# A change to a kernel

A Trainium2 kernel in Tile. Each change is traced through the code before it is run; then its result is given, and at the end why.

## The inputs

From the reference program:

~~~python
D_MODEL = 1024
BATCH = 1
SEQ = 512
DEPTH = 1
D_BRANCH = 512
N_BRANCHES = 3
EPS = 1e-6
GMLP_CHUNK = 128
GMLP_GROUPS = 4
GMLP_GDIM = D_BRANCH // GMLP_GROUPS
GLA_HEADS = 4
GLA_DK = D_BRANCH // 2 // GLA_HEADS
GLA_DV = D_BRANCH // GLA_HEADS
GLA_GATE_RANK = 16
GLA_GATE_TAU = 16.0
GLA_CHUNK = 64
DSA_HEADS = 4
DSA_HDIM = D_BRANCH // DSA_HEADS
DSA_IDX_HEADS = 4
DSA_IDX_DIM = 64
DSA_QBLOCK = 128
DSA_TOPK_MAX = 256
N_BUCKETS = 32
MAX_DISTANCE = 128
N_GROUPS = 4
EXPERTS_PER_GROUP = 4
N_EXPERTS = N_GROUPS * EXPERTS_PER_GROUP
D_EXPERT = 256
TOPK_IN_GROUP = 2
IN_SIZES = (
    D_BRANCH, D_BRANCH,
    GLA_HEADS * GLA_DK, GLA_HEADS * GLA_DK,
    GLA_HEADS * GLA_DV, GLA_HEADS * GLA_DV,
    GLA_GATE_RANK,
    DSA_HEADS * DSA_HDIM, DSA_HEADS * DSA_HDIM, DSA_HEADS * DSA_HDIM,
    DSA_IDX_HEADS * DSA_IDX_DIM, DSA_IDX_DIM, DSA_IDX_HEADS,
    N_BRANCHES * D_MODEL,
)
N_IN = sum(IN_SIZES)
kernel_name = "hybrid_gmlp_gla_dsa_hier_moe"
~~~

The reference program's inputs, by name, type and shape:

~~~text
x: float32 [1, 512, 1024]
c: float32 [1, 1024]
w_mod: float32 [1, 1024, 6144]
b_mod: float32 [1, 6144]
g_norm1: float32 [1, 1024]
g_norm2: float32 [1, 1024]
w_in: float32 [1, 1024, 7508]
gmlp_ln_g: float32 [1, 512]
gmlp_ln_b: float32 [1, 512]
gmlp_w_s: float32 [1, 4, 128, 128]
gmlp_b_s: float32 [1, 4, 128]
gla_w_gate2: float32 [1, 16, 256]
gla_b_gate: float32 [1, 256]
gla_norm_g: float32 [1, 128]
dsa_qnorm_g: float32 [1, 128]
dsa_knorm_g: float32 [1, 128]
rel_bias: float32 [32, 4]
w_branch: float32 [1, 3, 512, 1024]
b_branch_gate: float32 [1, 3, 1024]
w_out: float32 [1, 1024, 1024]
w_group: float32 [1, 1024, 4]
b_group: float32 [1, 4]
w_router: float32 [1, 1024, 16]
b_router: float32 [1, 16]
w_exp_gate: float32 [1, 16, 1024, 256]
w_exp_up: float32 [1, 16, 1024, 256]
w_exp_down: float32 [1, 16, 256, 1024]
~~~

## The kernel

This version passes the check below. Parts that the changes do not touch are left out, as marked.

~~~python
import math
from contextlib import ExitStack
from types import SimpleNamespace
import numpy as np
import concourse.bass as bass
import concourse.tile as tile
from concourse import mybir
from concourse.bass import ds
from concourse._compat import with_exitstack
FT = mybir.dt.float32
FR = mybir.dt.float32r
I32 = mybir.dt.int32
AF = mybir.ActivationFunctionType
OP = mybir.AluOpType
AX = mybir.AxisListType
# ... lines 16 to 26 left out
COLS = {"au": 0, "av": 512, "gq": 1024, "gk": 1280, "gv": 1536, "gr": 2048, "lr": 2560, "dq": 2576,
        "dk": 3088, "dv": 3600, "iq": 4112, "ik": 4368, "iw": 4432, "ga": 4436}
TOK = [n + str(i) for n in ("gv", "gr", "av", "dq", "dk", "dv") for i in range(2)]
C_IOTA, C_TOK, C_KC, C_KT, C_KE, C_KO, C_LST = 0, 128, 132, 180, 228, 276, 324
C_END = 452
PRE = 4
# ... lines 33 to 48 left out
def constants():
# ... lines 50 to 82 left out
    oh = (np.arange(32)[:, None] == bucket[::-1][None, :]).astype(np.float32)
    return np.eye(128, dtype=np.float32), c, neg, oh, tl
def lay_out(a):
# ... lines 86 to 93 left out
    for n in TILES_T:
        if n == "sp":
            blocks[n] = sp
        else:
            c0 = COLS[n[:2]] + 128 * int(n[2:])
# ... lines 99 to 101 left out
    for n in TOK:
        c0 = COLS[n[:2]] + 256 * int(n[2:])
# ... lines 104 to 106 left out
    bm = f["b_mod"][0]
# ... lines 108 to 130 left out
PV_G1, PV_SH, PV_SC, PV_BG, PV_Q, PV_K, PV_C, PV_G2 = 0, 8, 16, 24, 48, 49, 50, 58
def bcast(ap, n, off=0, p=128):
    return bass.AP(tensor=ap.tensor, offset=ap.offset + off, ap=[[0, p], [1, n]])
# ... lines 134 to 142 left out
        for _, n, g in due:
# ... lines 144 to 151 left out
def trunk(ctx: ExitStack, tc: tile.TileContext, I, out, dbg=None):
# ... lines 153 to 157 left out
    V, A, G, T, SY = nc.vector, nc.scalar, nc.gpsimd, nc.tensor, nc.sync
    consts = ctx.enter_context(tc.tile_pool(name="consts", bufs=1))
    dram = ctx.enter_context(tc.tile_pool(name="dram", bufs=1, space=DRAM))
    pmm = ctx.enter_context(tc.tile_pool(name="pmm", bufs=3, space=PSUM))
    pms = ctx.enter_context(tc.tile_pool(name="pms", bufs=5, space=PSUM))
    sm = ctx.enter_context(tc.tile_pool(name="sm", bufs=2))
    ph1 = ExitStack()
    def pool(name, st=ph1, bufs=1, side="left"):
        return st.enter_context(tc.tile_pool(name=name, bufs=bufs, side=side, reuse_waits="tile"))
# ... lines 167 to 169 left out
    wps = ExitStack()
# ... lines 171 to 176 left out
    BUFS = {"Y": 2, "YB": 2, "MG": 2, "T1": 1, "T2": 1, "T3": 1, "E": 2}
    def bank(name="ms"):
        return (pmm if name == "mm" else pms).tile([128, 512], FT, name="bank_" + name)
    def sml(name="s"):
        return sp_.tile([128, 512], FT, name=name, tag="s")
    def big(tag, name, dt=FT, n=2048):
        return {"Y": mp, "YB": mp, "T1": bp, "T2": bp}.get(tag, bt_).tile([128, n], dt, name=name, tag=tag, bufs=BUFS[tag])
    def pair(tag, name):
        return [big(tag, name + x, FR).rearrange("p (k t) -> p k t", k=4) for x in "hl"]
    def mm3(o, l, r, first, last, order=((0, 0), (0, 1), (1, 0))):
# ... lines 187 to 192 left out
    def split(hi, lo, src, eng=None, scale=None):
        if scale is None:
            A.activation(hi, src, AF.Copy)
            (eng or V).tensor_tensor(lo, src, hi.bitcast(FT), OP.subtract)
        else:
            A.activation(hi, src, AF.Copy, scale=scale)
            V.scalar_tensor_tensor(lo, src, scale, hi.bitcast(FT), OP.mult, OP.subtract)
    ident = consts.tile([128, 128], FT, name="ident")
    pv = consts.tile([128, 66], FT, name="pv")
# ... lines 202 to 204 left out
    ones_c = consts.tile([128, 128], FR, name="ones_c")
# ... lines 206 to 223 left out
    def split_unit(raw, k, hl=None, eng=None):
# ... lines 225 to 235 left out
        {"V": V, "G": G}[eng].tensor_tensor(fu[i][1], first_raw[i], fu[i][0].bitcast(FT), OP.subtract)
# ... lines 237 to 261 left out
    def x_t(ti, dcs=range(7)):
# ... lines 263 to 302 left out
        {"V": V, "G": G}[eng].tensor_tensor(hT[1][:, dc], hf_.pop(dc), hT[0][:, dc].bitcast(FT), OP.subtract)
# ... lines 304 to 315 left out
        for _ in range(n):
# ... lines 317 to 348 left out
    mod_d = dram.tile([2, 1024], FT, name="mod_d")
    wv = Weave()
    R = SimpleNamespace()
# ... lines 352 to 354 left out
        for _ in range(min(n, len(bg))):
# ... lines 356 to 404 left out
    def job_m(name, evac, hl=None):
# ... lines 406 to 429 left out
    def indexer():
# ... lines 431 to 454 left out
        for ti in range(NT):
# ... lines 456 to 459 left out
        lst = []
        for ti in (1, 2, 3):
# ... lines 462 to 487 left out
        for r, _, f in sorted(lst, key=lambda a: (a[0], a[1])):
# ... lines 489 to 498 left out
        SY.dma_start(m_d, bass.AP(tensor=u_d.tensor, offset=u_d.offset, ap=[[0, 128], [640, 4], [1, 640]]))
    gqk_t = big("T1", "gqkT").rearrange("p (a h t) -> p a h t", a=2, h=2)
    st = {}
# ... lines 502 to 524 left out
    def gla():
        ghl, gv, sg, yb = st["ghl"], st["gv"], st["sg"], st["yb"]
        P = c1.tile([128, 2, 256], FT, name="P")
# ... lines 528 to 675 left out
    def gmlp_ln():
# ... lines 677 to 689 left out
        rv = sm.tile([128, 4], FT, name="lrs", bufs=1)
        for ti in range(NT):
# ... lines 692 to 696 left out
        for ti in range(NT):
# ... lines 698 to 814 left out
    def qk_norm(qr, nm, i, j):
        dst = st["qT" if nm == "dq" else "kT"]
        sq = sml("sq")
        qr4 = qr.rearrange("p (a c) -> p a c", a=4)
        G.tensor_tensor(sq, qr, qr, OP.mult)
# ... lines 820 to 822 left out
        V.tensor_reduce(s4, sq.rearrange("p (a c) -> p a c", a=4), AX.X, OP.add)
        rsqrt(r4, s4, 1.0 / 128, 4)
        V.tensor_tensor(qr4, qr4, r4[:, :, None].to_broadcast([128, 4, 128]), OP.mult)
# ... lines 826 to 831 left out
        if nm == "dq":
            A.activation(o, pi, AF.Copy, scale=gqk)
        else:
            A.activation(o, pi, AF.Copy)
    def mod_unit(hf, kt, q):
        def fn(raw):
            if (kt, q) == (0, 0):
                st["acc", hf] = big("E", "acc")
            st["accn", hf] = st.get(("accn", hf), 0) + 1
            acc = st["acc", hf]
            c = slice(1024 * q, 1024 * q + 1024)
# ... lines 843 to 847 left out
    def mod_rows(hf):
        while st.get(("accn", hf), 0) < 16:
            yield 1
        acc = st["acc", hf]
        o = st["mod", hf] = big("T3" if hf else "E", "modb")
        hl = []
        def halves(j):
# ... lines 855 to 857 left out
            h = [sp_.tile([128, 512], FR, name="acc" + x, tag="s") for x in "hl"]
            A.activation(h[0], c, AF.Copy)
            G.tensor_tensor(h[1], c, h[0].bitcast(FT), OP.subtract)
            hl.append(h)
# ... lines 862 to 864 left out
        for j in range(4):
            s = slice(j * 512, (j + 1) * 512)
            halves(j + 2)
            gain = hf == 1 and j < 2
            bm = acc[:, s] if gain else o[:, s]
            A.dma_start(bm, bcast(I["b_mod"], 512, off=2048 * (hf + 1) + j * 512))
            if gain:
                A.dma_start(o[:, s], bcast(I["g_norm2"], 512, off=512 * j))
            b = bank()
            for i in range(2):
                T.matmul(b, ones_c, hl[j][i], start=i == 0, stop=i == 1)
            yield 1
            V.tensor_tensor(bm, b, bm, OP.add)
# ... lines 878 to 889 stand in the diff
        V.tensor_copy(R.tok, tk[:, :, None].to_broadcast([128, 4, 4]))
        for i in (0, 3):
            G.tensor_copy(R.tw[:, :, :, i], tk[:, None, :].to_broadcast([128, 16, 4]))
# ... lines 893 to 899 stand in the diff
        t2 = sml("shr")
        V.tensor_reduce(t2[:, 0:27], t.rearrange("p k n -> p n k"), AX.X, OP.add)
        yield 2
        b = bank()
        T.matmul(b[:, 0:27], ones_c.bitcast(FT), t2[:, 0:27], start=True, stop=True)
        yield 1
        V.tensor_tensor(R.brb, R.brb, b[:, 0:27], OP.add)
    mods = [(hf, kt, q) for hf in (1, 0) for kt in range(8) for q in range(2)]
    def some_mods(n):
        for _ in range(min(n, len(mods))):
            m = mods.pop(0)
            job_a(*m, mod_unit(*m))
    for nm in ("dq", "dk"):
        for i in range(2):
            def ev(b, j, i=i, nm=nm):
                qr = sml("qr")
                A.activation(qr, b.rearrange("p t c -> p (t c)"), AF.Copy)
                wv.start(qk_norm(qr, nm, i, j), 1)
            job_m(f"{nm}{i}", ev)
            if (nm, i) == ("dk", 0):
                def f():
                    while not st.get("gla_done"):
# ... lines 922 to 926 left out
    for i in range(2):
        def ev(b, j, i=i):
            A.activation(st["dv"][:, 2 * j:2 * j + 2, i * 256:(i + 1) * 256], b, AF.Copy)
        job_m(f"dv{i}", ev)
        some_mods(MODS[2])
    def attend(h, ti):
        wd = 128 * (ti + 1)
        qT, kT, dv = st["qT"], st["kT"], st["dv"]
        if ti == 0:
            bt = sml("bt")
            SY.dma_start(bt, bass.AP(tensor=m_d.tensor, offset=m_d.offset + h * 640 + 127, ap=[[4 * 640 - 1, 128], [1, 512]]))
# ... lines 938 to 943 left out
        L = sml("L")
        V.scalar_tensor_tensor(L[:, 0:wd], b[:, 0:wd], 128 ** -0.5, bt[:, 384 - 128 * ti:512], OP.mult, OP.add)
        mx, nm, z, rz = [sm.tile([128, 1], FT, name=n, bufs=3) for n in ("mx", "nmx", "z", "rz")]
# ... lines 947 to 949 left out
        A.activation(L[:, 0:wd], L[:, 0:wd], AF.Exp, bias=nm, accum_out=z)
# ... lines 951 to 956 left out
        pT = sml("pT")
        A.activation(pT[:, 0:wd], pt[:, 0:wd], AF.Copy)
# ... lines 959 to 990 left out
    RAWS = ["E"] + ["X"] * 5 + ["MG", "MG", "T1", "T2"]
    NRAW = 2 * len(RAWS) + 2
    raws, ids, duo = {}, {}, {}
    wset = lambda e: e if e <= EX else e - 1
    EX, GL = 6, 13
# ... lines 996 to 1000 left out
    for e in range(16):
        nxt = [(e + 1, 0), (e + 1, 1)] if e < 15 else []
        SEQ += ([(e, 2), (e, 3)] + nxt if e == PRE - 1 else nxt + [(e, 2), (e, 3)]) + [(e, 4), (e, 5)]
    AT = {x: j for j, x in enumerate(SEQ)}
    held = []
    def load_raw(j, hold=False, eng=SY):
        if j >= 96:
            return
        if hold:
            held.append(j)
            return
        e, i = SEQ[j]
        if e >= PRE:
            if e not in ids:
                v = R.ex_i if e == EX else R.perm[:, e - PRE:e - PRE + 1]
                ids[e] = nc.sync.value_load(v[0:1], min_val=0, max_val=15)
            e = ids[e]
        if j >= NRAW:
            raws[j] = raws[j - NRAW]
            if j % 2 == 0:
                duo[j] = duo[j - NRAW]
        elif j % 2:
            raws[j] = raws[j - 1, 1]
        else:
            k = RAWS[j // 2] if j < 2 * len(RAWS) else "P"
            t = {"X": lambda: R.rawx.tile([128, 2048], FT, name="raw_x"),
                 "P": lambda: R.ep.tile([128, 2048], FT, name="raw_p", bufs=1)}.get(k, lambda: big(k, "raw_e"))()
            raws[j], raws[j, 1] = t[:, 0:1024], t[:, 1024:2048]
            duo[j] = t
        hf = i // 2 if i < 4 else i - 4
        if eng is SY and HOLD_FROM <= j < HOLD_TO:
            SY.value_load(raws[j - AHEAD][0:1, 0:1].bitcast(I32))
        eng.dma_start(raws[j], expert_src(e, i % 2 if i < 4 else 2)[:, hf * 1024:hf * 1024 + 1024])
    def load_x():
        st["x1"] = [big(t, "x1").rearrange("p (t c) -> p t c", t=2) for t in ("T1", "T2")]
        for j in range(2):
            SY.dma_start(st["x1"][j], I["x"][256 * j:256 * j + 256].rearrange("(t p) d -> p t d", p=128))
    def f():
        while not st.get("att_done"):
            wv.tick()
        st["mgs"] = [[big(t, "mgs", FR).rearrange("p (k t) -> p k t", k=4) for t in r] for r in (("Y", "Y"), ("YB", "YB"))]
# ... lines 1042 to 1045 left out
    branch(2)
    def f():
        for i in range(2):
            dump(f"mg{i}", st["mg"][i])
        hps.close()
        rp = pool("rp", ctx, side="right")
# ... lines 1052 to 1058 stand in the diff
        G.memset(R.EL, OFF)
        G.memset(R.MT, OFF)
        A.dma_start(R.wrs, I["wr"].rearrange("(k p) n -> p k n", p=128))
# ... lines 1062 to 1068 stand in the diff
    jobs.insert(len(jobs) - 1, f)
    h2_d = dram.tile([512, 1024], FT, name="h2_d")
    X1 = lambda t: st["x1"][t // 2][:, t % 2]
    xT, part = {}, [0] * 4
    def out_evac(t, c0, n, b):
        c = slice(c0, c0 + n)
        u = sml("mx1")[:, 0:n]
        V.tensor_tensor(u, b, st["mod", 0][:, c], OP.mult)
        V.tensor_tensor(X1(t)[:, c], X1(t)[:, c], u, OP.add)
        sq = sml("sq2")[:, 0:n]
        A.activation(sq, X1(t)[:, c], AF.Square, scale=1.0 / 32, accum_out=R.ssp[:, t, part[t]:part[t] + 1])
        part[t] += 1
    def x1_t(t, c0, n, eng=None):
        b = bank()
        for i in range(0, n, 128):
            T.transpose(b[:, i:i + 128], X1(t)[:, c0 + i:c0 + i + 128], ident)
        d = sml("x1T")
        if eng is None:
            A.activation(d[:, 0:n], b[:, 0:n], AF.Copy)
        else:
# ... lines 1089 to 1102 stand in the diff
    def norm2(t):
# ... lines 1104 to 1144 stand in the diff
        ng = R.nmem[:, ts, 16:20]
        V.tensor_tensor(ng, r[:, :, 0:4], lg[:, :, 0:4], OP.is_equal)
        for t in pair_:
            V.scalar_tensor_tensor(R.EL[:, t, 0:16].rearrange("p (g e) -> p g e", g=4), ng[:, t - t0, :, None].to_broadcast([128, 4, 4]), NEG,
                                   R.LG[:, t, 11:27].rearrange("p (g e) -> p g e", g=4), OP.mult, OP.add)
        m8 = R.sm2.tile([128, 2, 8], FT, name="rt_8")
        for t in pair_:
            V.max(m8[:, t - t0], R.EL[:, t, 0:16])
        V.tensor_copy(m2[:, :, 0:2], m8[:, :, 0:2])
        r2 = R.sm2.tile([128, 2, 22], FT, name="rt_r")
        for t in pair_:
            V.match_replace(r2[:, t - t0], R.MT[:, 1, t], R.EL[:, t], -OFF)
        V.tensor_tensor(R.mem[:, ts, 16:20], r[:, :, 0:4], lg[:, :, 0:4], OP.not_equal)
        V.tensor_tensor(R.mem[:, ts, 0:16], r2[:, :, 0:16], el[:, :, 0:16], OP.not_equal)
        V.tensor_tensor(R.nmem[:, ts, 0:16], r2[:, :, 0:16], el[:, :, 0:16], OP.is_equal)
    def weights():
        e16, e4, z = R.e16, R.e4, R.z
        V.tensor_tensor(e16, R.EL[:, :, 0:16], R.MT[:, 1, :, 0:1].to_broadcast([128, 4, 16]), OP.subtract)
        V.tensor_tensor(e4, R.LG[:, :, 0:4], R.MT[:, 0, :, 0:1].to_broadcast([128, 4, 4]), OP.subtract)
        A.activation(e16, e16, AF.Exp)
        A.activation(e4, e4, AF.Exp)
        V.tensor_tensor(e16, e16, R.mem[:, :, 0:16].bitcast(FT), OP.mult)
        V.tensor_reduce(z[:, 0], e16, AX.X, OP.add)
        V.tensor_reduce(z[:, 1], e4, AX.X, OP.add)
        V.tensor_tensor(z[:, 0], z[:, 0], z[:, 1], OP.mult)
        V.reciprocal(z[:, 0], z[:, 0])
        V.tensor_tensor(R.PC[:, 0:16, 5:9].rearrange("p e t -> p t e"), e16, z[:, 0, :, None].to_broadcast([128, 4, 16]), OP.mult)
    def tile_chain(t):
        x1_t(t, 512, 512)
        norm_pre(t)
# ... lines 1175 to 1193 stand in the diff
        for q in range(2):
            u = ("w", I["w_out"].rearrange("(k p) n -> p k n", p=128)[:, 4 * q:4 * q + 4, g * 256:g * 256 + 256], 4)
            us_o += add_units([u])
    ob = {}
    def out_mm(t, g, kts):
        if (t, g) not in ob:
            ob[t, g] = bank("mm")
# ... lines 1201 to 1203 left out
    def half_t(t):
        x1_t(t, 0, 512)
        yield 2
        logits(t, range(4))
    def f():
# ... lines 1209 to 1211 left out
        for t, g in seq:
            parts = {(0, 0): [[(0, k7)]], (1, 0): [[(1, k7), (0, (7,)), (1, (7,))]]}.get((t, g), [[(t, range(4))], [(t, range(4, 8))]] if g > 1 else [[(t, range(8))]])
# ... lines 1214 to 1217 left out
                chunk(us_o[:2 * g + 2], go)
            for t_ in {(0, 0): (), (1, 0): (0, 1)}.get((t, g), (t,)):
                if (t_, g) == (3, 3):
                    norm_pre(3)
                out_evac(t_, 256 * g, 256, ob[t_, g][:, 0:256])
            if g == 1:
# ... lines 1224 to 1234 stand in the diff
    prefetch(1, 3)
# ... lines 1236 to 1247 stand in the diff
    gp = pool("gp", es, bufs=5)
    ep = R.ep = pool("ep", es, bufs=2)
    wfull = {}
    def native(w):
        return (0, 1) if w == 0 else (1,)
    def native_dn(w):
        return (0, 1) if w == 0 else ()
    def w_units(w):
# ... lines 1256 to 1259 left out
        def gu_unit(q, i):
            hf = q // 2
            if hf in nat:
                if i == 0:
                    t = duo[AT[w, 2 * hf]].rearrange("p (i k c) -> p k i c", i=2, k=4)
                    gu.append([t[:, 2 * (q % 2):2 * (q % 2) + 2]])
                return
            if len(gu) == q:
                gu.append([gp.tile([128, 2, 512], FR, name="gu" + x) for x in "hl"])
            c = slice(i * 256, i * 256 + 256)
            j = 2 * hf + i
            split(gu[q][0][:, :, c], gu[q][1][:, :, c], r(j)[:, 2 * (q % 2):2 * (q % 2) + 2])
            if q % 2:
                load_raw(AT[w, j] + NRAW, hold="placed" not in st)
        def dn_unit(q):
# ... lines 1275 to 1277 left out
            if w == 15:
                dn.append([gp.tile([128, 2, 512], FR, name="gu" + x).rearrange("p k c -> p (k c)") for x in "hl"])
            else:
                dn.append([ep.tile([128, 1024], FR, name=f"dn{x}{q}", bufs=1) for x in "hl"])
            split(dn[q][0], dn[q][1], r(4 + q))
        return [lambda q=q, i=i: gu_unit(q, i) for q in range(4) for i in range(2)] + [lambda q=q: dn_unit(q) for q in range(2)]
    def used(e):
        w = wset(e)
        if e == EX:
            return
        for hf in native(w):
            for i in range(2):
                load_raw(AT[w, 2 * hf + i] + NRAW, hold="placed" not in st)
        for q in range(2):
            if q not in native_dn(w):
# ... lines 1293 to 1301 stand in the diff
        oh_[e] = oh
    def slot_rows(e, b=None):
        if b is None:
# ... lines 1305 to 1315 stand in the diff
        for ti in range(NT):
            T.matmul(b[:, 0:4], oh[:, ti], twe[:, ti], start=ti == 0, stop=ti == 3)
        wsl = R.sm2.tile([128, 2], FT, name="wsl", bufs=8)
        V.tensor_copy(wsl, b[:, 1:3])
        V.tensor_tensor(wsl[:, 0:1], wsl[:, 0:1], wsl[:, 1:2], OP.add)
# ... lines 1321 to 1338 stand in the diff
        X = X_.pop(e)
        XT_[e] = []
        for hf in range(2):
            nat = hf in native(wset(e))
            XT = [ep.tile([128, 4, 128], FT, name="XTf", bufs=2)] if nat else [ep.tile([128, 4, 128], FR, name="XT" + x, bufs=2) for x in "hl"]
            b = bank()
            for k in range(4):
                T.transpose(b[:, k * 128:(k + 1) * 128], X[:, 4 * hf + k::8], ident)
            b = b.rearrange("p (k t) -> p k t", k=4)
            if nat:
                A.activation(XT[0], b, AF.Copy)
            else:
                split(XT[0], XT[1], b)
            XT_[e].append(XT)
    gb = {}
    def gate_up(e, kts):
        if e not in gb:
            gb[e] = bank("mm")
        for kt in kts:
            x, w = XT_[e][kt // 4], wfull[wset(e)][0][kt // 2]
            if len(w) == 1:
                T.matmul(gb[e], x[0][:, kt % 4], w[0][:, kt % 2], start=kt == 0, stop=kt == 7)
            else:
                mm3(gb[e], [t[:, kt % 4] for t in x], [t[:, kt % 2] for t in w], kt == 0, kt == 7)
# ... lines 1363 to 1372 stand in the diff
        for k in range(2):
            T.transpose(b[:, k * 128:(k + 1) * 128], act[:, k:256:2], ident)
        nat = native_dn(wset(e))
        b = b[:, 0:256].rearrange("p (k t) -> p k t", k=2)
        if len(nat) < 2:
            aT = [sp_.tile([128, 512], FR, name="aT", tag="s")[:, 0:256].rearrange("p (k t) -> p k t", k=2) for _ in range(2)]
            if nat:
                q = 1 - nat[0]
                split(aT[0][:, q], aT[1][:, q], b[:, q])
            else:
                split(aT[0], aT[1], b)
        if nat:
            aF = sml("aF")[:, 0:256].rearrange("p (k t) -> p k t", k=2)
            A.activation(aF, b, AF.Copy)
        aT_[e] = [[aF[:, k]] if k in nat else [t[:, k] for t in aT] for k in range(2)]
    def down(e, js=(0, 1)):
# ... lines 1389 to 1441 stand in the diff
        del held[:n]
    gs, gn = R.gs[:, 0], R.gs[:, 1]
    iota = lambda n, o=0: R.cst[:, C_IOTA + o:C_IOTA + o + n]
    def hi_lo(dst, src):
        V.tensor_copy(dst[..., 0], src)
        V.tensor_tensor(dst[..., 1], src, dst[..., 0].bitcast(FT), OP.subtract)
    def lightest():
        t3 = R.sm2.tile([128, 3], FT, name="g_t", bufs=1)
        m1 = R.sm2.tile([128, 1], FT, name="g_m", bufs=1)
        V.scalar_tensor_tensor(t3, R.PC[:, 17:20, 4], 4.0, iota(3), OP.mult, OP.add)
        V.tensor_reduce(m1, t3, AX.X, OP.min)
        V.tensor_scalar(gs, t3, m1, None, OP.is_equal)
        V.tensor_scalar(gn, gs, -1.0, 1.0, OP.mult, OP.add)
        t = R.sm2.tile([128, 2, 4, 10], FT, name="pl_t", bufs=1)
        g4 = lambda g: R.PC[:, 4 * g:4 * g + 4]
        for i in range(2):
            V.tensor_scalar(t[:, i], g4(2), gs[:, 2 * i:2 * i + 1], None, OP.mult)
# ... lines 1459 to 1486 stand in the diff
        sl, k2, s16, m = t("ksl", 48), t("kk2", 48), t("ks16", 16), t("km", 16, 9)
        V.tensor_reduce(mx, R.key, AX.X, OP.max)
        V.tensor_scalar(sl, R.key, mx, None, OP.is_equal)
        V.tensor_tensor(k2, sl, R.cst[:, C_KE:C_KE + 48], OP.mult)
        V.tensor_reduce(ee, k2, AX.X, OP.add)
        V.tensor_copy(R.ex_i, ee)
        V.tensor_reduce(s16, sl.rearrange("p (e c) -> p e c", c=3), AX.X, OP.add)
        V.tensor_tensor(k2, sl, R.cst[:, C_KO:C_KO + 48], OP.mult)
        V.tensor_reduce(oo, k2, AX.X, OP.add)
        V.tensor_tensor(m, R.PC[:, 0:16, 0:9], s16[:, :, None].to_broadcast([128, 16, 9]), OP.mult)
        V.tensor_reduce(R.eb[:, 0:9], m.rearrange("p e k -> p k e"), AX.X, OP.add)
        V.tensor_scalar(R.posx, R.eb[:, 0:4], oo, None, OP.subtract)
        hi_lo(R.twx[:, :, 1:3], R.eb[:, 5:9])
        V.tensor_scalar(k2, sl, -1.0, 1.0, OP.mult, OP.add)
        V.tensor_tensor(R.key, R.key, k2, OP.mult)
    def overflow():
        t = lambda n, *k: R.sm2.tile([128] + list(k), FT, name=n, bufs=1)
        k6, s6, n5, mx = t("k_6", 6), t("k_s6", 6), t("k_n5", 5), t("k_mx", 1)
        m6, a5, b5 = t("k_m6", 6, 10), t("k_a5", 5, 10), t("k_b5", 5, 10)
        P6, P5 = R.PP[:, 2:8], R.PP[:, 3:8]
        V.scalar_tensor_tensor(k6, P6[:, :, 4], 128.0, iota(6, 1), OP.is_gt, OP.mult)
        V.tensor_scalar(k6[:, 0:1], k6[:, 0:1], 0.5, None, OP.max)
        V.tensor_reduce(mx, k6, AX.X, OP.max)
        V.tensor_scalar(s6, k6, mx, None, OP.is_equal)
        yield
        V.tensor_tensor(m6, P6, s6[:, :, None].to_broadcast([128, 6, 10]), OP.mult)
        V.tensor_reduce(R.eb, m6.rearrange("p e k -> p k e"), AX.X, OP.add)
        V.tensor_copy(R.ex_i, R.eb[:, 9:10])
        V.tensor_scalar(R.posx, R.eb[:, 0:4], 128.0, None, OP.subtract)
        yield
        hi_lo(R.twx[:, :, 1:3], R.eb[:, 5:9])
        V.tensor_scalar(n5, s6[:, 1:6], -1.0, 1.0, OP.mult, OP.add)
        V.tensor_tensor(b5, P6[:, None, 0].to_broadcast([128, 5, 10]), s6[:, 1:6, None].to_broadcast([128, 5, 10]), OP.mult)
        V.tensor_tensor(a5, P5, n5[:, :, None].to_broadcast([128, 5, 10]), OP.mult)
# ... lines 1521 to 1523 left out
        hi_lo(R.tw[:, 7:12, :, 1:3], P5[:, :, 5:9])
        yield
        s16 = t("k_s16", 16)
        V.tensor_scalar(s16, iota(16), R.eb[:, 9:10], None, OP.is_equal)
        V.tensor_scalar(s16, s16, -1.0, 1.0, OP.mult, OP.add)
        V.tensor_scalar(R.PL, R.PC[:, 4:8], gs[:, 0:1], None, OP.mult)
        V.tensor_scalar(R.posL, R.PC[:, 17, 0:4], gs[:, 0:1], None, OP.mult)
        for g in (2, 3):
            V.scalar_tensor_tensor(R.PL, R.PC[:, 4 * g:4 * g + 4], gs[:, g - 1:g], R.PL, OP.mult, OP.add)
            V.scalar_tensor_tensor(R.posL, R.PC[:, 16 + g, 0:4], gs[:, g - 1:g], R.posL, OP.mult, OP.add)
        V.tensor_copy(R.perm[:, 8:12], R.PL[:, :, 9])
        yield
        hi_lo(R.twL.rearrange("p t e i -> p e t i"), R.PL[:, :, 5:9])
        yield
        pw = t("k_pw", 3, 4, 5)
        for g in (1, 2, 3):
            V.tensor_scalar(pw[:, g - 1], R.PC[:, None, 16 + g, 0:5].to_broadcast([128, 4, 5]), gs[:, g - 1:g], None, OP.mult)
        yield
# ... lines 1542 to 1547 stand in the diff
        V.tensor_tensor(k3[:, :, 0], k3[:, :, 0], s16, OP.mult)
        yield
        V.tensor_reduce(mx, R.key, AX.X, OP.add)
# ... lines 1551 to 1612 stand in the diff
    act_t(e - 1)
    for d in U[4:8]:
        d()
    gate_up(e, (2, 3))
    down(e - 1, (0,))
    DN[0]()
    gate_up(e, range(4, 8))
    DN[1]()
# ... lines 1621 to 1629 left out
    def expert(rv):
        raw = []
        for i in range(3):
            raw.append(lp.tile([128, 2048], FT, name=f"raw{i}"))
            SY.dma_start(raw[i], expert_src(rv, i))
        oh = lp.tile([128, 4, 128], FR, name="oh")
        V.tensor_tensor(oh, R.cst[:, None, C_IOTA:C_IOTA + 128].to_broadcast([128, 4, 128]),
                        R.posx[:, :, None].to_broadcast([128, 4, 128]), OP.is_equal)
        b = bank()
        for ti in range(NT):
            T.matmul(b[:, 0:4], oh[:, ti], R.twx[:, ti], start=ti == 0, stop=ti == 3)
        idx = lp.tile([128, 1], I32, name="idx")
        V.tensor_copy(idx, b[:, 0:1])
# ... lines 1643 to 1645 left out
        X = lp.tile([128, 1024], FT, name="X")
        G.indirect_dma_start(X, None, h2_d, bass.IndirectOffsetOnAxis(idx[:, 0:1], 0))
        gu = [lp.tile([128, 8, 512], FR, name="gu" + x) for x in "hl"]
        dn = [lp.tile([128, 2, 1024], FR, name="dn" + x) for x in "hl"]
        XT = [lp.tile([128, 8, 128], FR, name="XT" + x) for x in "hl"]
        for i in range(2):
            c = slice(i * 256, i * 256 + 256)
            split(gu[0][:, :, c], gu[1][:, :, c], raw[i].rearrange("p (k c) -> p k c", k=8))
        split(dn[0], dn[1], raw[2].rearrange("p (k c) -> p k c", k=2))
        for hf in range(2):
            b = bank()
            for k in range(4):
                T.transpose(b[:, k * 128:(k + 1) * 128], X[:, 4 * hf + k::8], ident)
            s = slice(4 * hf, 4 * hf + 4)
            split(XT[0][:, s], XT[1][:, s], b.rearrange("p (k t) -> p k t", k=4))
        b = bank("mm")
        for kt in range(8):
            mm3(b, [x[:, kt] for x in XT], [g[:, kt] for g in gu], kt == 0, kt == 7)
# ... lines 1664 to 1669 left out
        aT = [lp.tile([128, 2, 128], FR, name="aT" + x) for x in "hl"]
        split(aT[0], aT[1], b[:, 0:256].rearrange("p (k t) -> p k t", k=2))
        y = lp.tile([128, 1024], FT, name="y")
        for j in range(2):
            b = bank("mm")
# ... lines 1675 to 1677 left out
            V.scalar_tensor_tensor(y[:, c], b, wsl[:, 0:1], st["mod", 1][:, 1024 + 512 * j:1536 + 512 * j], OP.mult, OP.mult)
# ... lines 1679 to 1694 left out
~~~

## The check

Each version is built for the chip and then run in the instruction-level simulator with its race detector on. The run must end, and the outputs must be finite and agree with the reference within bounds. A version can fail by a data race, a semaphore race, a deadlock, NaN or inf, wrong values, a read of memory that it has not written, or a refusal by the build. The simulator fills memory that was never written with NaN and refuses most reads of bytes that still belong to an earlier tile. Tile gives a tile its slot at its first write; tiles of one tag take their slots in the order in which the code first writes them, while other ready work may be reordered; a deadlock over slots is found when the kernel is built.

## Change 1, to the kernel above

~~~diff
--- before.py
+++ after.py
@@ -878,12 +878,13 @@
             if gain:
                 V.scalar_tensor_tensor(o[:, s], bm, 1.0, o[:, s], OP.add, OP.mult)
             if hf == (j < 2):
-                A.dma_start(mod_d[1 - hf:2 - hf, 512 * (j % 2):512 * (j % 2) + 512], bm[0:1])
+                A.dma_start(mod_d[1 - hf:2 - hf, 512 * (j % 2):512 * (j % 2) + 512], (o[:, s] if gain else bm)[0:1])
             yield 1
     def router_consts():
         lst = sml("lst")[:, 0:128]
         A.dma_start(lst, I["cst"][:, C_LST:C_END])
         A.dma_start(R.mcol, mod_d.rearrange("a (k p) -> p a k", p=128))
+        A.dma_start(R.mcolx, mod_d.rearrange("a (p k) -> p a k", k=8))
         yield 5
         V.tensor_copy(R.lst, lst)
         tk = R.cst[:, C_TOK:C_TOK + 4]
@@ -893,7 +894,6 @@
             G.tensor_copy(R.twx[:, :, i], tk)
         G.tensor_copy(R.PC[:, :, 9], R.cst[:, C_IOTA:C_IOTA + 20])
         G.memset(R.PC[:, 16:20, 5:9], 0.0)
-        V.scalar_tensor_tensor(R.mcol[:, 0], R.mcol[:, 0], 1.0, pv[:, PV_G2:PV_G2 + 8], OP.add, OP.mult)
         t = sml("shw")[:, 0:216].rearrange("p (k n) -> p k n", k=8)
         V.tensor_tensor(t, R.wrs, R.mcol[:, 1, :, None].to_broadcast([128, 8, 27]), OP.mult)
         V.tensor_tensor(R.wrs, R.wrs, R.mcol[:, 0, :, None].to_broadcast([128, 8, 27]), OP.mult)
@@ -1052,7 +1052,7 @@
         R.sm2 = pool("sm2", ctx, 2, side="right")
         for n, shp, dt in (("cst", [C_LST], FT), ("wrs", [8, 27], FT), ("brb", [27], FT), ("ex_i", [1], I32), ("ssp", [4, 4], FT), ("ssum", [4], FT),
                            ("rs2", [4], FT), ("LG", [4, 27], FT), ("EL", [4, 22], FT), ("MT", [2, 4, 8], FT),
-                           ("mem", [4, 20], FR), ("lst", [128], FR), ("tok", [4, 4], FR), ("e16", [4, 16], FT), ("e4", [4, 4], FT), ("z", [2, 4], FT), ("nmem", [4, 20], FT), ("mcol", [2, 8], FT), ("PC", [20, 10], FT), ("PP", [8, 10], FT), ("PL", [4, 10], FT),
+                           ("mem", [4, 20], FR), ("lst", [128], FR), ("tok", [4, 4], FR), ("e16", [4, 16], FT), ("e4", [4, 4], FT), ("z", [2, 4], FT), ("nmem", [4, 20], FT), ("mcol", [2, 8], FT), ("mcolx", [2, 8], FT), ("gm", [4, 2], FR), ("pen", [4], FT), ("p0", [4], FT), ("tw0", [4, 4, 2], FR), ("PC", [20, 10], FT), ("PP", [8, 10], FT), ("PL", [4, 10], FT),
                            ("tw", [16, 4, 4], FR), ("twx", [4, 4], FR), ("posx", [4], FT), ("eb", [10], FT), ("perm", [12], I32), ("key", [48], FT), ("pa", [4, 20], FT),
                            ("gs", [2, 3], FT), ("posL", [4], FT), ("twL", [4, 4, 2], FR), ("nov_i", [1], I32)):
             setattr(R, n, rp.tile([128] + shp, dt, name=n))
@@ -1062,7 +1062,6 @@
         A.dma_start(R.brb, bcast(I["br"], 27))
         A.dma_start(R.cst, I["cst"][:, 0:C_LST])
         wv.start(router_consts(), 1)
-        R.xg = pool("xgp", wps).tile([128, 1024], FT, name="xg")
         R.rawx = pool("rawx", ctx, bufs=5, side="right")
         for j in range(4):
             load_raw(j)
@@ -1089,14 +1088,12 @@
             eng.tensor_copy(d[:, 0:n], b[:, 0:n])
         for i in range(0, n, 128):
             xT[t, (c0 + i) // 128] = d[:, i:i + 128]
-    def logits(t, ks, last=7, b=None):
+    def logits(t, ks, b=None):
         b = b or bank()
         for k in ks:
             T.matmul(b[:, 0:27], xT.pop((t, k)), R.wrs[:, k], start=k in (0, 4), stop=k in (3, 7))
         if 3 in ks:
             V.tensor_copy(R.LG[:, t], b[:, 0:27])
-        elif 7 in ks:
-            V.tensor_tensor(R.LG[:, t], R.LG[:, t], b[:, 0:27], OP.add)
         return b
     def norm_pre(t):
         V.tensor_reduce(R.ssum[:, t:t + 1], R.ssp[:, t, 0:3], AX.X, OP.add)
@@ -1104,41 +1101,42 @@
         s = R.sm2.tile([128, 1], FT, name="ms2")
         V.scalar_tensor_tensor(s, R.ssp[:, t, 3:4], EPS, R.ssum[:, t:t + 1], OP.add, OP.add)
         G.tensor_tensor(R.rs2[:, t:t + 1], s, mhalf[:, 0:1], OP.pow)
-    def norm_lg(t):
+    def norm_lg(t, b):
         V.scalar_tensor_tensor(R.LG[:, t], R.LG[:, t], R.rs2[:, t:t + 1], R.brb, OP.mult, OP.add)
-    def h2_gain(t, c0, n):
-        c = slice(c0, c0 + n)
-        G.tensor_tensor(R.xg[:, c], X1(t)[:, c], st["mod", 1][:, c], OP.mult)
-    def h2_rows(t, hf, mode):
+        V.scalar_tensor_tensor(R.LG[:, t], b[:, 0:27], R.rs2[:, t:t + 1], R.LG[:, t], OP.mult, OP.add)
+    def h2_rows(t, hf):
         s = slice(hf * 512, hf * 512 + 512)
-        s2 = slice(1024 + hf * 512, 1024 + hf * 512 + 512)
         h2 = sml("h2")
-        rs, sh = R.rs2[:, t:t + 1], st["mod", 0][:, s2]
-        if mode[0] == "V":
-            V.scalar_tensor_tensor(h2, X1(t)[:, s], rs, st["mod", 1][:, s], OP.mult, OP.mult)
-        elif mode == "A":
-            A.activation(h2, X1(t)[:, s], AF.Copy, scale=rs)
-            G.tensor_tensor(h2, h2, st["mod", 1][:, s], OP.mult)
-        elif mode == "gA":
-            A.activation(h2, R.xg[:, s], AF.Copy, scale=rs)
-        if mode == "gV":
-            V.scalar_tensor_tensor(h2, R.xg[:, s], rs, sh, OP.mult, OP.add)
-        else:
-            def end(eng=G):
-                eng.tensor_tensor(h2, h2, sh, OP.add)
-                SY.dma_start(h2_d[t * 128:(t + 1) * 128, s], h2)
-            if mode == "VV":
-                return lambda: end(V)
-            end()
-            return
+        V.scalar_tensor_tensor(h2, X1(t)[:, s], R.rs2[:, t:t + 1], st["mod", 1][:, s], OP.mult, OP.mult)
+        V.tensor_tensor(h2, h2, st["mod", 0][:, 1024 + hf * 512:1536 + hf * 512], OP.add)
         SY.dma_start(h2_d[t * 128:(t + 1) * 128, s], h2)
+    def group(t):
+        m1 = R.MT[:, 0, t, 0:1]
+        V.tensor_reduce(m1, R.LG[:, t, 0:4], AX.X, OP.max)
+        V.tensor_tensor(R.gm[:, t], R.LG[:, t, 0:2], m1.to_broadcast([128, 2]), OP.is_equal)
+        V.tensor_scalar(R.pen[:, t:t + 1], R.gm[:, t, 0:1].bitcast(FT), -1024.0, 1024.0, OP.mult, OP.add)
+    def group_ranks(t):
+        if t == 0:
+            st["rg"] = bank()
+            st["oh0"] = sml("oh0").rearrange("p (t j) -> p t j", t=4)
+        for tj in range(t + 1):
+            T.matmul(st["rg"][:, 2 * t:2 * t + 2], R.lst if tj == t else ones_c, R.gm[:, tj], start=tj == 0, stop=tj == t)
+    def group_hot(t):
+        p0 = R.p0[:, t:t + 1]
+        V.tensor_tensor(p0, st["rg"][:, 2 * t:2 * t + 1], R.pen[:, t:t + 1], OP.add)
+        V.tensor_scalar(st["oh0"][:, t], R.cst[:, C_IOTA:C_IOTA + 128], p0, R.rs2[:, t:t + 1], OP.is_equal, OP.mult)
+    def gather(t, ks=range(8)):
+        if "X0" not in st:
+            st["X0"] = [bank(), bank()]
+        for k in ks:
+            T.matmul(st["X0"][k // 4][:, (k % 4) * 128:(k % 4) * 128 + 128], X1(t)[:, k::8], st["oh0"][:, t],
+                     start=t == 0 and k % 4 == 0, stop=t == 3 and k % 4 == 3)
     def out_rows(t):
         SY.dma_start(out[t * 128:(t + 1) * 128], X1(t))
     def route(t0):
         ts = slice(t0, t0 + 2)
         pair_ = range(t0, t0 + 2)
         lg, el, m1, m2 = R.LG[:, ts], R.EL[:, ts], R.MT[:, 0, ts], R.MT[:, 1, ts]
-        V.tensor_reduce(m1[:, :, 0:1], lg[:, :, 0:4], AX.X, OP.max)
         r = R.sm2.tile([128, 2, 11], FT, name="rt_g")
         for t in pair_:
             V.match_replace(r[:, t - t0], R.MT[:, 0, t], R.LG[:, t, 0:11], -OFF)
@@ -1175,19 +1173,18 @@
         norm2(t)
         out_rows(t)
         yield 2 if t < 2 else 1
-        logits(t, range(4, 8))
-        norm_lg(t)
-        if t == 1:
-            route(0)
+        norm_lg(t, logits(t, range(4, 8)))
+        group(t)
         yield 1
-        h2_rows(t, 1, "A" if t < 1 else "V")
+        group_ranks(t)
         if t < 2:
-            h2_rows(t, 0, "V")
-        else:
-            st["h2"] = h2_rows(t, 0, "VV")
+            h2_rows(t, 1)
+            yield 1
+        group_hot(t)
+        if t < 2:
+            h2_rows(t, 0)
     def last_half():
         x1_t(3, 512, 256)
-        h2_gain(3, 512, 256)
         yield 1
     us_o = []
     for g in range(4):
@@ -1224,11 +1221,11 @@
                 wv.start(half_t(t), 1)
             elif g == 3 and t < 3:
                 wv.start(tile_chain(t), 1)
-            if (t, g) == (2, 2):
-                h2_gain(3, 0, 512)
             if (t, g) == (3, 2):
                 wv.start(last_half(), 1)
-            for j in {(3, 1): (2,), (0, 2): (3,), (1, 2): (4,), (0, 3): (5,), (1, 3): (6,), (2, 2): (7,), (3, 2): (8,)}.get((t, g), ()):
+                route(0)
+                gather(0)
+            for j in {(3, 1): (2,), (0, 2): (3,), (1, 2): (4,), (0, 3): (5,), (1, 3): (6,), (2, 2): (7,)}.get((t, g), ()):
                 load_raw(2 * j)
                 load_raw(2 * j + 1)
     job_f(f)
@@ -1236,12 +1233,7 @@
     load_consts()
     prefetch(3, 5, 3)
     go_all()
-    def busy(n):
-        for _ in range(n):
-            T.matmul(wb, ones_c, ones_c[:, None, :].to_broadcast([128, 4, 128]), start=True, stop=True)
-    wb = bank("mm")
     lb = logits(3, (4, 5))
-    busy(3)
     wv.drain()
     wps.close()
     es = ExitStack()
@@ -1293,9 +1285,12 @@
                 load_raw(AT[w, 4 + q] + NRAW)
     oh_, X_, wsl_, idx_, XT_, act_, aT_, yb_ = {}, {}, {}, {}, {}, {}, {}, {}
     NE = 17
-    def one_hot(e, po=None):
-        if po is None:
-            po = R.PC[:, e, 0:4] if e < PRE else R.eb[:, 0:4] if e == EX else R.posx if e == EX + 1 else R.posL if e == GL else R.PP[:, wset(e) - PRE, 0:4]
+    GR0 = range(4)
+    shared = lambda e: e in GR0 or e >= GL
+    first = lambda e: not shared(e) or e in (0, GL)
+    last = lambda e: not shared(e) or e in (GR0[-1], NE - 1)
+    def one_hot(e):
+        po = R.PC[:, 16, 0:4] if e == 0 else R.eb[:, 0:4] if e == EX else R.posx if e == EX + 1 else R.posL if e == GL else R.PP[:, wset(e) - PRE, 0:4]
         oh = sp_.tile([128, 512], FR, name="oh", tag="s").rearrange("p (t j) -> p t j", t=4)
         V.tensor_tensor(oh, R.cst[:, None, C_IOTA:C_IOTA + 128].to_broadcast([128, 4, 128]),
                         po[:, :, None].to_broadcast([128, 4, 128]), OP.is_equal)
@@ -1305,11 +1300,11 @@
             b = bank()
             for ti in range(NT):
                 T.matmul(b[:, 0:4], oh_[e][:, ti], R.tok[:, ti], start=ti == 0, stop=ti == 3)
-        idx = R.sm2.tile([128, 1], I32, name="idx", bufs=8)
+        idx = idx_[e] = R.sm2.tile([128, 1], I32, name="idx", bufs=8)
         V.tensor_copy(idx, b[:, 0:1])
-        X = st["mod", 1][:, 0:1024] if e % 2 else ep.tile([128, 1024], FT, name="X", bufs=1)
-        G.indirect_dma_start(X, None, h2_d, bass.IndirectOffsetOnAxis(idx[:, 0:1], 0))
-        X_[e], idx_[e] = X, idx
+        if e:
+            X = X_[e] = st["mod", 1][:, 0:1024] if e % 2 else ep.tile([128, 1024], FT, name="X", bufs=1)
+            G.indirect_dma_start(X, None, h2_d, bass.IndirectOffsetOnAxis(idx[:, 0:1], 0))
     def slot_w(e):
         twe = R.twx if e in (EX, EX + 1) else R.tw[:, wset(e)]
         b, oh = bank(), oh_.pop(e)
@@ -1321,18 +1316,31 @@
         wsl_[e] = wsl
         return b
     def slots(e):
-        if e < GL:
+        if not shared(e):
             slot_rows(e, slot_w(e))
             return
         slot_rows(e)
         b, oh = bank(), oh_.pop(e)
         for ti in range(NT):
-            T.matmul(b[:, 0:8], oh[:, ti], R.twL[:, ti], start=ti == 0, stop=ti == 3)
+            T.matmul(b[:, 0:8], oh[:, ti], (R.twL if e else R.tw0)[:, ti], start=ti == 0, stop=ti == 3)
         w8 = R.sm2.tile([128, 4, 2], FT, name="w8", bufs=1)
         V.tensor_copy(w8, b[:, 0:8].rearrange("p (e i) -> p e i", e=4))
         V.tensor_tensor(w8[:, :, 0], w8[:, :, 0], w8[:, :, 1], OP.add)
-        wsl_[GL] = w8
+        wsl_[e] = w8
+    def x_group():
+        XT = [ep.tile([128, 4, 128], FT, name="XTf", bufs=2) for _ in range(2)]
+        for k in range(8):
+            A.activation(XT[k // 4][:, k % 4], st["X0"][k // 4][:, (k % 4) * 128:(k % 4) * 128 + 128], AF.Identity,
+                         bias=R.mcolx[:, 1, k:k + 1], scale=R.mcolx[:, 0, k:k + 1])
+        XT_[0] = [[x] for x in XT]
+    def x_halves():
+        XT = [ep.tile([128, 4, 128], FR, name="XT" + x, bufs=2) for x in "hl"]
+        split(XT[0], XT[1], XT_[0][0][0])
+        for e in GR0[1:]:
+            XT_[e] = [XT, XT_[0][1]]
     def x_rows(e):
+        if e in GR0:
+            return
         if e > GL:
             XT_[e] = XT_[GL]
             return
@@ -1363,10 +1371,11 @@
     def activate(e):
         b, act = gb.pop(e), sml("act")
         A.activation(act[:, 0:256], b[:, 0:256], AF.Silu)
-        if e < GL:
+        if not shared(e):
             V.tensor_tensor(act[:, 0:256], act[:, 0:256], b[:, 256:512], OP.mult)
         else:
-            V.scalar_tensor_tensor(act[:, 0:256], act[:, 0:256], wsl_[GL][:, e - GL, 0:1], b[:, 256:512], OP.mult, OP.mult)
+            e0 = GL if e >= GL else 0
+            V.scalar_tensor_tensor(act[:, 0:256], act[:, 0:256], wsl_[e0][:, e - e0, 0:1], b[:, 256:512], OP.mult, OP.mult)
         act_[e] = act
     def act_t(e):
         b, act = bank(), act_.pop(e)
@@ -1389,53 +1398,55 @@
         dn, aT = wfull[wset(e)][1], aT_[e]
         y = st["mod", 0][:, 1024 * (min(e, GL) % 2):1024 * (min(e, GL) % 2) + 1024]
         for j in js:
-            if e <= GL:
+            if first(e):
                 yb_[j] = bank()
             b = yb_[j]
             c = slice(j * 512, j * 512 + 512)
             for k in range(2):
-                s0, s1 = e <= GL and k == 0, (e < GL or e == NE - 1) and k == 1
+                s0, s1 = first(e) and k == 0, last(e) and k == 1
                 if len(dn[k]) == 1:
                     T.matmul(b, aT[k][0], dn[k][0][:, c], start=s0, stop=s1)
                 else:
                     mm3(b, aT[k], [x[:, c] for x in dn[k]], s0, s1)
             g = st["mod", 1][:, 1024 + 512 * j:1536 + 512 * j]
-            if e < GL:
+            if not shared(e):
                 V.scalar_tensor_tensor(y[:, c], b, wsl_[e][:, 0:1], g, OP.mult, OP.mult)
-            elif e == NE - 1:
+            elif last(e):
                 V.tensor_tensor(y[:, c], b, g, OP.mult)
         if e != EX and js[-1] == 1:
             for q in native_dn(wset(e)):
                 load_raw(AT[wset(e), 4 + q] + NRAW)
-        if GL <= e < NE - 1:
-            return
-        e = min(e, GL)
-        G.indirect_dma_start(out, bass.IndirectOffsetOnAxis(idx_[e][:, 0:1], 0), y, None, compute_op=OP.add)
+        if last(e):
+            i = idx_[GL if e >= GL else 0 if e in GR0 else e]
+            G.indirect_dma_start(out, bass.IndirectOffsetOnAxis(i[:, 0:1], 0), y, None, compute_op=OP.add)
     U = w_units(0)
-    x1_t(3, 768, 256)
-    busy(3)
-    norm2(3)
-    st.pop("h2")()
-    h2_rows(3, 0, "gV")
-    out_rows(3)
-    h2_gain(3, 768, 256)
-    logits(3, (6, 7), b=lb)
-    norm_lg(3)
-    rb, cb = bank(), bank()
+    rb = bank("mm")
+    cb = rb[:, 80:100]
     def ranks(tm):
         for tj in tm:
             for ti in range(tj, 4):
-                T.matmul(rb[:, ti * 20:(ti + 1) * 20], R.lst if ti == tj else ones_c, R.mem[:, tj], start=tj == ti == 0, stop=tj == 3)
-            T.matmul(cb[:, 0:20], ones_c, R.mem[:, tj], start=tj == 0, stop=tj == 3)
-    h2_rows(3, 1, "gA")
-    U[0]()
+                T.matmul(rb[:, ti * 20:(ti + 1) * 20], R.lst if ti == tj else ones_c, R.mem[:, tj], start=tj == ti == 0, stop=False)
+            T.matmul(cb, ones_c, R.mem[:, tj], start=False, stop=tj == 3)
+    gather(1, range(5))
+    x1_t(3, 768, 256)
+    norm2(3)
+    gather(1, range(5, 8))
+    logits(3, (6, 7), b=lb)
+    norm_lg(3, lb)
+    group(3)
+    ranks((0, 1))
+    gather(2, range(3))
+    group_ranks(3)
+    group_hot(3)
+    gather(2, range(3, 8))
+    gather(3)
+    x_group()
+    out_rows(3)
+    for u in U:
+        u()
+    for j in (16, 17, 20, 21):
+        load_raw(j)
     route(2)
-    U[2]()
-    ranks((0, 1))
-    busy(10)
-    ranks((2, 3))
-    busy(8)
-    load_raw(18)
     def flush(n):
         for j in held[:n]:
             load_raw(j, eng=A if SEQ[j][0] < PRE else SY)
@@ -1459,28 +1470,14 @@
         for i in range(2):
             V.scalar_tensor_tensor(R.PP[:, 4 * i:4 * i + 4], g4(1 + 2 * i), gn[:, 2 * i:2 * i + 1], t[:, i], OP.mult, OP.add)
         V.tensor_copy(R.perm[:, 0:8], R.PP[:, :, 9])
-    tokb = R.cst[:, C_TOK:C_TOK + 4]
-    rv = rb[:, 0:80].rearrange("p (t e) -> p t e", t=4)
-    V.scalar_tensor_tensor(R.pa, rv, -2.0, tokb[:, :, None].to_broadcast([128, 4, 20]), OP.mult, OP.add)
-    V.tensor_tensor(R.pa, R.pa, cb[:, None, 0:20].to_broadcast([128, 4, 20]), OP.add)
-    V.tensor_tensor(R.pa, R.pa, R.nmem, OP.mult)
-    V.tensor_tensor(R.PC[:, :, 0:4].rearrange("p e t -> p t e"), R.pa, rv, OP.add)
-    U[4]()
-    one_hot(0)
-    U[1]()
-    slot_rows(0)
-    busy(5)
-    one_hot(1)
-    U[6]()
-    U[3]()
-    slot_rows(1)
-    SY.value_load(idx_[1][0:1, 0:1])
-    for j in range(19, NRAW):
-        load_raw(j)
-    V.tensor_copy(R.PC[:, :, 4], cb[:, 0:20])
-    one_hot(2)
-    busy(12)
-    weights()
+    def positions():
+        tokb = R.cst[:, C_TOK:C_TOK + 4]
+        rv = rb[:, 0:80].rearrange("p (t e) -> p t e", t=4)
+        V.scalar_tensor_tensor(R.pa, rv, -2.0, tokb[:, :, None].to_broadcast([128, 4, 20]), OP.mult, OP.add)
+        V.tensor_tensor(R.pa, R.pa, cb[:, None].to_broadcast([128, 4, 20]), OP.add)
+        V.tensor_tensor(R.pa, R.pa, R.nmem, OP.mult)
+        V.tensor_tensor(R.PC[:, :, 0:4].rearrange("p e t -> p t e"), R.pa, rv, OP.add)
+        V.tensor_copy(R.PC[:, :, 4], cb)
     def choose(tiles):
         t = lambda n, *k: tiles.tile([128] + list(k), FT, name=n, bufs=1)
         mx, ee, oo = t("kmx", 1), t("kee", 1), t("koo", 1)
@@ -1542,6 +1539,7 @@
         for g in (1, 2, 3):
             pg = R.PC[:, 4 * g:4 * g + 4, 0:5]
             V.scalar_tensor_tensor(pg, pg, gn[:, g - 1:g], pw[:, g - 1], OP.mult, OP.add)
+        V.tensor_copy(R.PC[:, 0:4, 0:5], R.PC[:, 16:17, 0:5].to_broadcast([128, 4, 5]))
         yield
         k3 = R.key.rearrange("p (e c) -> p e c", c=3)
         V.tensor_tensor(k3, R.PC[:, 0:16, 4:5].to_broadcast([128, 16, 3]), R.cst[:, C_KT:C_KT + 48].rearrange("p (e c) -> p e c", c=3), OP.is_gt)
@@ -1551,62 +1549,68 @@
         V.tensor_copy(R.nov_i, mx)
         V.tensor_tensor(R.key, R.key, R.cst[:, C_KC:C_KC + 48], OP.mult)
         yield
-    U[5]()
-    x_rows(0)
-    slot_rows(2)
-    lightest()
-    st["placed"] = True
-    flush(9)
-    U[7]()
-    hi_lo(R.tw[:, 0:4, :, 1:3], R.PC[:, 0:4, 5:9])
-    hi_lo(R.tw[:, 4:6, :, 1:3], R.PP[:, 0:2, 5:9])
     ov = overflow()
-    DN = U[8:]
-    none = [lambda: None] * 8
+    DN = []
+    none = [lambda: None] * 10
     for e in range(NE - 1):
         U = none if e == EX else w_units(wset(e + 1))
         gate_up(e, (0, 1))
         if e == 0:
-            one_hot(3)
-            flush(9)
+            x_halves()
         U[0]()
         U[1]()
-        next(ov, None)
+        if e == 0:
+            ranks((2, 3))
+            positions()
+            weights()
+        else:
+            next(ov, None)
         gate_up(e, (2, 3))
         if e:
             act_t(e - 1)
+        if e == 0:
+            lightest()
+            st["placed"] = True
+            flush(9)
+            one_hot(0)
+            hi_lo(R.tw0.rearrange("p t e i -> p e t i"), R.PC[:, 0:4, 5:9])
         U[2]()
         U[3]()
-        if e < 1:
-            next(ov, None)
         x_rows(e + 1)
-        if e + 3 <= GL:
+        if e + 3 <= GL and e:
             slots(e + 3)
-        if e + 4 <= GL:
+        if e + 4 <= GL and e:
             one_hot(e + 4)
         gate_up(e, (4, 5))
+        if e == 0:
+            slots(0)
+            h2_rows(2, 0)
+            h2_rows(2, 1)
         if e < NE - 2:
             U[4]()
             U[5]()
         if e:
             down(e - 1)
-        else:
-            for i in range(3):
-                slot_w(i)
         for d in DN[:1]:
             d()
-        if e < 1:
-            next(ov, None)
         gate_up(e, (6, 7))
         activate(e)
+        if e == 0:
+            h2_rows(3, 0)
+            h2_rows(3, 1)
+            for j in (18, 19):
+                load_raw(j)
+            hi_lo(R.tw[:, 4:6, :, 1:3], R.PP[:, 0:2, 5:9])
+            one_hot(4)
         for d in DN[1:]:
             d()
         used(e)
         if e < NE - 2:
             U[6]()
             U[7]()
-        if e < 1:
-            next(ov, None)
+        if e == 0:
+            for _ in range(3):
+                next(ov)
         DN = U[8:]
     e = NE - 1
     gate_up(e, (0, 1))
~~~

### Trace

1. Hunks in order.
   - `mod_rows` stores the gained row in `mod_d`.
   - `router_consts` adds a second read, `R.mcolx`, and drops the `pv` gain step.
   - The `rp` list gains `mcolx`, `gm`, `pen`, `p0`, `tw0` (64+32+16+16+128 = 256 bytes of data). `R.xg` (4 KiB) goes.
   - `logits` returns its bank, and `norm_lg` adds it.
   - `h2_rows` is simplified.
   - New: `group`, `group_ranks` (bank `rg`), `group_hot` (tile `oh0`, tag "s"), `gather` (two banks `X0`).
   - `route(0)` and `gather(0)` move to (3,2). Raw loads 16 to 21 move. `busy` goes.
   - Experts 0 to 3 become one shared group: `x_group`, `x_halves`, `tw0`, `yb_` over four experts.
   - `rb` and `cb` share one "mm" bank.
   - Placement work moves into loop trip e = 0, and `overflow` steps shift.

2. `mod_d`. For hf = 1, j = 0,1, `o[:, s]` holds (bm+1)*g_norm2 before the DMA. That is what the removed line made from `PV_G2`. For hf = 0, j = 2,3, `bm` is the shift. `R.mcolx` with "(p k)", k=8, puts d = 8p+k at [p, k]. `gather` uses `X1(t)[:, k::8]`, whose column m is d = 8m+k, so the rows match. The activation gives gain*x*rs2 + shift with [128,1] pointers, which ScalarE takes. `oh0` carries rs2 in its nonzero entries.

3. Do members land in the slots that the weights expect? `group_ranks` multiplies `R.lst` on the diagonal and `ones_c` for earlier tiles, as `ranks` does, so it gives the same rank. `pen` is 0 for a member and 1024 otherwise, and iota stops at 127. In `positions`, a member has nmem 0 and keeps `rv`. A nonmember gets tok - rv + count and fills later slots, with weight 0. Slots past the count in `XT_[0]` hold only the shift, are finite, and are multiplied by weight 0. The row indices stay unique for the accumulating scatter.

4. PSUM bits. `gather`: start only at t=0, k=0 (bank 0) and k=4 (bank 1). Columns k=1..3 find clear bits and overwrite, and t=1..3 add. `rg`: each t starts at tj=0 and clears the bank's bits. Columns of earlier t are finished and keep their data, since a first matmul clears bits and not bytes. `rb`: start at tj=ti=0, and `cb` at columns 80..99 uses start=False on clear bits, so it overwrites and then adds. No other start hits that bank before `positions`. Missing stop flags have no effect on the chip, by the Trainium skill's PSUM page.

5. Bank count, pms = 5. At the tail: `rg`, `X0` x2 and `lb` make 4, and the fifth serves `x1_t(3, 768, 256)` and the chain of tile 2, one at a time. Each is evacuated by A or V, which need nothing from later PE work. `norm_lg(3, lb)` frees `lb`, `group_hot(3)` frees `rg` and `x_group` frees both `X0`. In mm: `rb` and `gb[0]`, 2 of 3. In e = 1..4, `yb_` holds 2 of pms, and 3 remain for `slot_w`, `x_rows` and `act_t`. No cycle is found.

6. Is `oh0[:, 0]` traced before `gather(0)`? `tile_chain(0)` starts after (0,3), with start 1 and then yields 2, 1, 1: about five ticks. From the load map, (1,3), (2,2) and (3,2) seem to follow, two parts each, at least six parts. For `route(0)`, chain 1 reaches `norm_lg` and `group` after about three ticks and has at least four parts. The tick lines and `seq` are left out, so this margin is not proved. If one tick goes with each part, it holds.

7. Raw tiles. `RAWS[8]` is "T1" (j = 16,17) and `RAWS[9]` is "T2" (j = 18,19). T1 holds x1 of tiles 0,1. Its last reads are `gather(1)`, `h2_rows` and `out_rows`, all traced before `load_raw(16)`. T2 holds tiles 2,3. `h2_rows(3, 1)` precedes `load_raw(18)`. Expert 2 needs 16..19 at e = 1, which comes later. j = 20 and 21 take "P" in `ep`, with no need of 18.

   `SY.value_load(raws[j - AHEAD]...)` would fail if j - AHEAD named 18 or 19 too early. The constants are left out.

8. Does a load read `R.perm` or `R.ex_i` before it is written? If SEQ begins (0,0),(0,1), e = 0 loads 24,25 in U[2],U[3], which is expert 3 and needs no index. `native(1)` is (1,), so U[6],U[7] load nothing. `used(0)` loads 22,23,26,27, experts 4 and 5, after `lightest` wrote `perm`. Index 32, the first for `EX`, comes in `used(1)`, and `ex_i` is written by the three `next(ov)` at the end of e = 0. That order holds.

9. h2 rows. Gathers from `h2_d` now start with `slots(4)` at e = 1, and rows of tiles 2,3 are written in e = 0. `X` for odd e overlays `mod1[:, 0:1024]`, first at `slots(5)`, e = 2, past the last gain read. `y` for e = 3 overlays `mod0[:, 1024:2048]`, past the last shift read in e = 0.

10. Names read later. `one_hot(0)` and `tw0` follow `positions` and `weights`. `slots(0)` writes `wsl_[0]` before `activate(0)`. `one_hot(4)` comes before `slots(4)`, and `R.tw[:, 4:6]` is written in e = 0. `R.tw[:, 0:4]` columns 1:3 are unwritten, and `slot_w` never takes e < 4. `XT_[1..3]` pair a split first half with a plain second half, and `native(w)` is (1,) for those w. `XTf` bufs 2: `x_rows(4)` at e = 3 takes the slot of half 0, last read in e = 0. `w8` with bufs 1: the second comes at e = 10, after `activate(3)`.

11. Overflow of the first group: `R.PC[:, 0:4, 0:5]` takes the group's positions and count before `k3` reads them, and `choose` then subtracts its offset with the expert's own weights. Consistent with the shared slots. `down` scatters once at e = 3 through `idx_[0]`, written in `slot_rows(0)`.

12. Removed waits: `SY.value_load(idx_[1]...)` only paced SP, since its result was unused. `busy` wrote a scratch bank. Tag "s" now keeps `oh0` long, while the early hots for experts 1 to 3 disappear. The slot count is left out.

13. Weighing: no certain fault is found. The riskiest access is `gather(0)` reading `oh0[:, 0]`, closed only by the chain's tick count, then the SP value loads and the hidden slot count of "s". The forecast is that the version passes.

Verdict before the run: it passes the check (chance of passing: 73 in 100).

### Result

The version passed the check. It also gave the right result on a Trainium2 chip.

## Why change 1 passed

A near version read memory that it had not written, or went out of bounds:

~~~text
RuntimeError: Attempt to read data for sbuf tensor ex_i_4904 (id: 683) accessed memory that's potentially conflicting with
  - hTl_120 (line 251, id: 22)
~~~

From that version to this one:

~~~diff
--- before.py
+++ after.py
@@ -1564,5 +1564,5 @@
             positions()
             weights()
-        elif e > 1:
+        else:
             next(ov, None)
         gate_up(e, (2, 3))
@@ -1609,5 +1609,5 @@
             U[6]()
             U[7]()
-        if e == 1:
+        if e == 0:
             for _ in range(3):
                 next(ov)
~~~

The place most easily broken is the first SP read of `R.ex_i`. `load_raw` does `nc.sync.value_load` on it when `SEQ[j]` names expert `EX` = 6. `NRAW` is 2*10 + 2 = 22. If `SEQ` begins (0,0), (0,1), then `AT[1, 2]` = 10 and `used(1)` calls `load_raw(32)`, the first entry of expert 6.

`R.ex_i` is written in the second segment of `overflow()` by `V.tensor_copy(R.ex_i, R.eb[:, 9:10])`. Here `if e == 0:` runs `next(ov)` three times at the end of trip 0, so that write is issued one trip ahead of the read.

The near version ran those three calls under `if e == 1:`, after `used(e)` of the same trip, and `elif e > 1:` gave no earlier step. The load was therefore issued before any write to `R.ex_i`, and no dependency could hold it back. Its message names exactly that: a read of `ex_i` in bytes that still belong to `hTl`. The single step that `else:` adds in trip 1 would not have sufficed, since the first segment stops short of the copy. The rule, that most reads of bytes of an earlier tile are refused, comes from the check, and the message shows it for this read.

The trace in hindsight. The forecast was right. Step 8 decided the point that the near version broke: index 32 in `used(1)`, after "the three `next(ov)` at the end of e = 0". Its indices recount correctly: 24 and 25 are expert 3, while 22, 23, 26 and 27 are experts 4 and 5. One detail is off: step 7 has expert 2 needing raw tiles 18 and 19 at e = 1, but its `dn_unit` calls are kept in `DN` and run at e = 2; the order that step 7 concludes still holds. Step 8 assumed the left-out start of `SEQ`; step 6 guessed the tick margin; steps 7 and 12 left `AHEAD` and the slot count of tag "s" open. The pass settles that none of these breaks this build. Step 13 named `gather(0)` as the riskiest access and put the SP value loads after it without naming `R.ex_i`, which step 8 had closed.

To carry over. When generator steps that write an index are moved across loop trips, find the first load that reads the index, prefetches a fixed distance ahead included, and check that the writing segment is issued before it in program order.
